# A change to a kernel

A Trainium2 kernel in raw Bass. Each change is traced through the code before it is run; then its result is given, and at the end why.

## The inputs

From the reference program:

~~~python
D_MODEL = 1024
BATCH = 1
SEQ = 256
DEPTH = 1
HEAD_DIM = 64
DILATED_GROUPS = ((128, 1), (512, 4), (2048, 16))
N_DIL = len(DILATED_GROUPS)
HEADS_PER_GROUP = 8
N_ATTN_HEADS = N_DIL * HEADS_PER_GROUP
ATTN_WIDTH = N_ATTN_HEADS * HEAD_DIM
ATTN_OUT_WIDTH = HEADS_PER_GROUP * HEAD_DIM
ATTN_BLOCK = 128
N_REL_BUCKETS = 32
REL_MAX_DISTANCE = 2048
D_INNER = 2 * D_MODEL
SSM_HEAD_DIM = 64
N_SSM_HEADS = D_INNER // SSM_HEAD_DIM
N_SSM_GROUPS = 4
HEADS_PER_SSM_GROUP = N_SSM_HEADS // N_SSM_GROUPS
D_STATE = 128
CONV_WIDTH = 4
SSD_CHUNK = 128
XBC_WIDTH = D_INNER + 2 * N_SSM_GROUPS * D_STATE
N_BRANCHES = 2
D_FF = -(-8 * D_MODEL // (3 * 256)) * 256
IN_PROJ_WIDTH = 3 * ATTN_WIDTH + D_INNER + XBC_WIDTH + N_SSM_HEADS + N_BRANCHES * D_MODEL
EPS = 1e-6
DEPTH_2 = 4
GRID_W = 64
CTX_LEN = 256
N_MIXERS = 3
D_FF_2 = 4 * D_MODEL
GLA_HEADS = 4
GLA_KEY_DIM = D_MODEL // 2
GLA_VAL_DIM = D_MODEL
GLA_DK = GLA_KEY_DIM // GLA_HEADS
GLA_DV = GLA_VAL_DIM // GLA_HEADS
def setup_inputs(seed=0):
    out = dict(first_inputs(seed))
    for name, value in second_inputs(seed + 1).items():
        if name != "x":
            out[name + "_2"] = value
    return out
def setup_inputs(seed=0):
    import zlib
    import numpy as np
    out = dict(_drawn_inputs(seed))
    spreads = {}
    factors = {'norm1_w': 2.782,
     'conv_b': 3.427,
     'ssm_norm_w': 4.72,
     'norm2_w': 3.795,
     'g_norm_mix_2': 5.091,
     'g_norm_mlp_2': 3.401,
     'gla_b_g_2': 4.261,
     'gla_g_head_2': 8.0,
     'conv_b_pw1_2': 43.289,
     'conv_b_dw_2': 37.326,
     'conv_ln_g_2': 43.538,
     'conv_ln_b_2': 178.795,
     'conv_b_pw2_2': 64.0,
     'attn_g_q_2': 28.379,
     'attn_g_k_2': 25.991,
     'd_skip': 2.9}
    for name, (base, spread) in spreads.items():
        noise = np.random.default_rng([zlib.crc32(name.encode()), seed]).standard_normal(out[name].shape)
        drawn = base * np.exp(spread * noise) if base else spread * noise
        out[name] = __import__('jax').numpy.asarray(drawn.astype(out[name].dtype))
    for name, factor in factors.items():
        out[name] = (out[name] * factor).astype(out[name].dtype)
    return out
~~~

## The kernel

This version passes the check below. Parts that the changes do not touch are left out, as marked.

~~~python
from contextlib import ExitStack
import numpy as np
import concourse.bass as bass
from concourse import mybir
F32 = mybir.dt.float32
F32R = mybir.dt.float32r
ALU = mybir.AluOpType
ACT = mybir.ActivationFunctionType
AX = mybir.AxisListType
P = 128
D = 1024
KC = D // P
S = 256
T2 = 2 * S
# ... lines 15 to 27 left out
HD = 64
GROUP_HEADS = 8
DILATIONS = (1, 4, 16)
NG = len(DILATIONS)
# ... lines 32 to 41 left out
FC = FF // P
XC = XBC // P
LAYERS = 4
FF2 = 4 * D
GH = 4
DV = 256
GCH = 64
# ... lines 49 to 59 left out
VEC, NVEC = layout([
# ... lines 61 to 65 left out
CST, NCST = layout([("ident", P), ("ones", P), ("tri", P), ("blocks", P), ("causal", GCH), ("anticausal", GCH),
                    ("restart", T2), ("stripe", 32), ("heads", 4 * VGROUPS), ("one_row", 31 + VGROUPS)])
def constants():
# ... lines 69 to 92 left out
    mask = np.zeros((NG, 384), np.float32)
    for g, dil in enumerate(DILATIONS):
        ok = (dist >= 0) & (dist % dil == 0) & (dist // dil <= P)
        mask[g] = np.where(ok, 0.0, NEG)
# ... lines 97 to 105 left out
    half = HD // 2
# ... lines 107 to 115 left out
class Role:
    def __init__(self, eng, sems):
        self.eng, self.sems, self.n = eng, sems, {}
    def value(self, key):
        return self.n.get(key, 0)
    def next(self, name, k=1, key=None):
        key = key or "w " + name
        self.n[key] = self.n.get(key, 0) + k
        return self.sems[name], self.value(key)
    def made(self, name, k=1):
        self.n["m " + name] = self.n.get("m " + name, 0) + k
        return self.sems[name], k
    def answered(self, made, taken):
        return self.sems[taken], self.value("m " + made)
    def own(self, name):
        return self.sems[name], self.value("m " + name)
SEMS = (["raw_loaded%d" % i for i in range(RAW)] + [
# ... lines 133 to 135 left out
    "dve_step", "act_step", "norm_input", "square_ready", "square_summed", "sum_ready", "stat_read", "rstd_ready",
    "gate_ready", "rel_rows", "cin_ready", "conv_ready", "xbc_ready",
    "scores_ready", "piece_ready", "fill_taken", "z_sig", "z_gated", "logits_taken", "neg_max", "exp_ready", "recip_ready", "probs_ready", "turned_ready",
    "turned_taken", "values_ready",
# ... lines 140 to 146 stand in the diff
    "norm_ready", "norm_copied", "head_squares", "heads_summed", "qstat_read", "qn_ready", "rot_ready", "rot_taken"])
def unit_plan():
    u = []
# ... lines 150 to 228 left out
    rows = {"attn_branch": 4, ("ffn_out", 2): FC - 2 * KC}.get(what, KC)
# ... lines 230 to 244 left out
def place(nc, ctx):
# ... lines 246 to 248 left out
    b.vec = sb(ctx, "vec", [P, NVEC])
    b.cst = sb(ctx, "cst", [P, NCST])
# ... lines 251 to 254 left out
    b.part = [sb(ctx, f"part{i}", [P, T2]) for i in range(4)]
    b.rstd = sb(ctx, "rstd", [P, T2])
# ... lines 257 to 261 left out
    b.small = sb(ctx, "small", [P, 64])
# ... lines 263 to 269 left out
            b.bias = [sb(st, "bias", [P, 2 * NG, S])[:], b.x[:, 0:2 * NG, S:T2]]
# ... lines 271 to 275 left out
            b.turned = sb(st, "turned", [P, 4 * NG, P])
# ... lines 277 to 294 left out
    b.xn = [sb(ctx, f"xn{n}", [P, KC, T2], F32R) for n in ("hi", "lo")]
# ... lines 296 to 300 left out
    with ExitStack() as st:
        b.gqk = sb(st, "gqk", [P, 2 * GH, T2])
        b.gv = sb(st, "gv", [P, 4, D])
        b.silu = sb(st, "silu", [P, KC, T2])
        b.go = sb(st, "go", [P, 4, DV])
        b.g1 = sb(st, "g1", [48, T2])
        b.wg2 = sb(st, "wg2", [48, 512])
        two = lambda name, shape: [[sb(st, f"{name}{i}{j}", shape) for j in range(2)] for i in range(2)]
        b.ends, b.att = two("ends", [P, 8]), two("att", [P, 4, GCH])
        b.qb0 = [sb(st, f"qb{i}", [P, T2]) for i in range(2)]
        b.kdt0 = [sb(st, f"kdt{i}", [P, 4, P]) for i in range(2)]
        b.gs2 = [[b.sg[i][:, j * DV:(j + 1) * DV] for j in range(2)] for i in range(2)]
# ... lines 313 to 324 left out
    b.bank = [ctx.enter_context(nc.psum_tensor(f"bank{i}", [P, 512], F32)) for i in range(8)]
# ... lines 326 to 335 left out
    return sum(len(turned_groups(qt)) for _, qt in PAIRS)
# ... lines 337 to 353 left out
def gated_queries(b, h, d):
    return b.gqk[:, h, :] if d else b.qb0[h % 2][:]
def turned_keys(b, h, d):
    return b.gqk[:, GH + h, :].rearrange("p (a t) -> p a t", t=P) if d else b.kdt0[h % 2][:]
def asked(i):
    return S if i == LAYERS - 1 else T2
def decay_buffers(b, h, d):
# ... lines 361 to 366 stand in the diff
def paired(i, which):
    return i < LAYERS - 1 or which == 0
HEADS_OF_BLOCK = ((8, 9), (0, 1), (2, 3), (4, 5), (6, 7))
# ... lines 370 to 389 left out
    sp.dma_start(b.cst[:, o:o + w], dram["cst"][:, o:o + w]).then_inc(R.sems["first_loaded"], 16)
    sp.dma_start(b.vec[:, 0:KC], dram["vec"][:, 0:KC]).then_inc(R.sems["first_loaded"], 16)
# ... lines 392 to 406 left out
                sp.wait_ge(R.sems["chunk_taken"], 2 * at[("mlp_in", block[0][1] - 1), 0] + 2)
# ... lines 408 to 412 left out
            sp.dma_start(b.vec[:, KC:NVEC], dram["vec"][:, KC:NVEC]).then_inc(R.sems["params_loaded"], 16)
            sp.dma_start(b.cst[:, 0:o], dram["cst"][:, 0:o]).then_inc(R.sems["params_loaded"], 16)
            sp.dma_start(b.cst[:, o + w:NCST], dram["cst"][:, o + w:NCST]).then_inc(R.sems["params_loaded"], 16)
# ... lines 416 to 424 left out
def products(nc, b, R, pe, ring):
    mm = nc.tensor.matmul
    g = {"chunks": 0, "unit": 0, "norms": 0, "mods": 0}
    split, plain, at = places(ring)
    bank = b.bank
    cst = lambda name: b.cst[:, CST[name][0]:CST[name][0] + CST[name][1]]
    ident, ones, tri = cst("ident"), cst("ones"), cst("tri")
    def three(out, w, x, first, last):
        (wh, wl), (xh, xl) = w, x
        mm(out, wh, xh, start=first, stop=False)
        mm(out, wh, xl, start=False, stop=False)
        return mm(out, wl, xh, start=False, stop=last)
    def unit(x, t, kc=KC, k0=0, tokens_out=False, fresh=False, single=False,
# ... lines 438 to 443 left out
        for c in range(1 if single else 2):
            both = 2 if single else 1
# ... lines 446 to 470 left out
        made = lambda n: 2 if single and not n else 1
# ... lines 472 to 493 left out
    def slow_unit(x, t):
        s = g["unit"] % SPL
        pe.wait_ge(*R.next("lo_ready"))
        for c in range(2):
            R.next("chunk_taken")
            pe.wait_ge(R.sems["chunk_taken"], g["chunks"] - 1)
            for k in range(KC):
                last = three(bank[2 + c][:, 0:t], [w[s][:, k, c * P:(c + 1) * P] for w in (b.whi, b.wlo)],
                             [h[:, k, 0:t] for h in x], k == 0, k == KC - 1)
                if k == KC - 1:
                    last.then_inc(*R.made("chunk_ready"))
                    g["chunks"] += 1
                if k % 2:
                    yield
        g["unit"] += 1
    def mods(layer, n, bank_of_sums, first):
        for _ in range(n):
# ... lines 511 to 530 left out
        place, size, groups = together(m)
# ... lines 532 to 574 left out
    def keep_on(n, out):
        for _ in range(n):
            mm(out[:, :], ones, cst("restart"), start=True, stop=True)
# ... lines 578 to 587 left out
    pe.wait_ge(R.sems["dve_step"], 3)
    zeros = b.cond[:].rearrange("p k s -> p (k s)")
    for _ in range(8):
# ... lines 591 to 596 left out
        last = mm(bank[4][:, 0:S], ones, half_of(b.sg, c), start=False, stop=(c == KC // 2 - 1))
    last.then_inc(*R.made("sum_ready"))
    g["norms"] += 1
    for _ in range(18):
        mm(bank[7][:, 0:P], ones, ones, start=True, stop=True)
    unit(b.xn1, S, fresh=True, halves=True)
# ... lines 603 to 608 left out
        last = mm(bank[(4, 6, 7)[gr]][0:GROUP_HEADS, 0:384], b.relb[:, gr * GROUP_HEADS:(gr + 1) * GROUP_HEADS],
                  b.rel[:, 0:384], start=True, stop=True)
    last.then_inc(*R.made("rel_rows"))
    stage(6, b.xn1, S)
    stage(6, b.xn1, S, tokens_out=True)
    pe.wait_ge(R.sems["chunk_taken"], 2 * at["z"])
# ... lines 615 to 633 left out
        for _ in range(n):
# ... lines 635 to 650 left out
    def values(n):
        j, qt = PAIRS[n]
        pe.wait_ge(R.sems["turned_taken"], sum(len(turned_groups(q)) for _, q in PAIRS[:n + 1]))
        if qt == 0 and j:
            pe.wait_ge(R.sems["part_ready"], KC + j)
        tiles = [(gr, kt) for gr in range(NG) for kt in range(qt + 1)]
        for i, (gr, kt) in enumerate(tiles):
            for odd in range(2):
                base, col = HD * odd, (gr * GROUP_HEADS + 2 * j + odd) * HD
                last = mm(bank[5][base:base + HD, qt * P:(qt + 1) * P], b.v[:, kt, col:col + HD],
                          b.turned[:, odd * len(tiles) + i, :], start=(i == 0), stop=(i == len(tiles) - 1))
                if i == len(tiles) - 1:
                    last.then_inc(*R.made("values_ready"))
    def turn(n):
        j, qt = PAIRS[n]
        for group in turned_groups(qt):
            m = R.value("m turned_ready")
            if m >= 2:
                pe.wait_ge(R.sems["turned_taken"], m - 1)
            for i, (odd, gr, kt) in enumerate(group):
                pe.wait_ge(R.sems["exp_ready"], 2 * n + odd + 1)
                last = nc.tensor.transpose(bank[m % 2][:, i * P:(i + 1) * P],
                                           b.logits[n % 2][:, odd, gr, kt * P:(kt + 1) * P], ident)
            last.then_inc(*R.made("turned_ready"))
# ... lines 675 to 702 left out
    stage(4, b.ao, S, kc=4, fresh=True)
    stage(12, b.xn1, S)
    stage(1, b.xn1, S, tokens_out=True)
    pe.wait_ge(R.sems["chunk_taken"], 2 * at["gates"])
# ... lines 707 to 755 left out
        last = mm(bank[6][:, ct * 64 + 32:ct * 64 + 64], ones, b.dt[:, 2, ct, :], start=True, stop=True)
    last.then_inc(*R.made("sums_ready"))
    for gr in range(SSM_G):
        last = nc.tensor.transpose(bank[7][:, gr * P:(gr + 1) * P], b.bc[:, gr, 0:P], ident)
# ... lines 760 to 789 left out
    stage(1, b.big, S, fresh=True)
    group_sum(3)
    stage(3, b.big, S)
    stage(4, b.big, S, k0=KC, fresh=True)
    stage(4, b.big, S, fresh=True)
# ... lines 795 to 797 left out
        stage(n, b.xn1, S, fresh=(p == 0))
        stage(4, b.big, S, kc=n, fresh=True)
# ... lines 800 to 812 left out
    def gla(i, t):
        last_layer = i == LAYERS - 1
        gate_bank, turn_bank, o_bank = bank[4], bank[5], bank[6:8]
        def gate_input(h, d):
            if d or h:
                pe.wait_ge(*R.answered("zg_ready", "z_ready"))
                pe.wait_ge(*R.answered("att_ready", "att_taken"))
            mm(gate_bank[:, :], b.wg2[32 * d:32 * d + 16, h * P:(h + 1) * P], b.g1[32 * d:32 * d + 16, :],
               start=True, stop=True).then_inc(*R.made("zg_ready"))
        def weights(h, d):
            z, kd, eb, kb, cum = decay_buffers(b, h, d)
            pe.wait_ge(*R.next("kd_ready"))
            if d or h:
                pe.wait_ge(*R.answered("kdt_ready", "kdt_taken"))
                pe.wait_ge(*R.answered("att_ready", "att_taken"))
            for tt in range(4):
                last = nc.tensor.transpose(turn_bank[:, tt * P:(tt + 1) * P], kd[:, tt * P:(tt + 1) * P], ident)
            last.then_inc(*R.made("kdt_ready"))
            qb = gated_queries(b, h, d)
            for n in range(asked(i) // GCH):
                half = 64 * (n % 2)
                last = mm(gate_bank[half:half + 64, (n // 2) * GCH:(n // 2 + 1) * GCH],
                          kb[:, n * GCH:(n + 1) * GCH], qb[:, n * GCH:(n + 1) * GCH], start=True, stop=True)
            last.then_inc(*R.made("att_ready"))
        def turn(h, c, tiles, out):
# ... lines 838 to 848 stand in the diff
        pe.wait_ge(R.sems["chunk_taken"], 2 * at[("gla_qk", i // 3)])
        stage(2, b.xn, asked(i), beside=first_gates, ahead=1)
        stage(2, b.xn, T2)
        stage(4, b.xn, T2, tokens_out=True, beside=first_weights)
        for _ in slow_unit(b.xn, t):
# ... lines 854 to 864 stand in the diff
                half = [64 * (n[d] % 2) for d in range(2)]
# ... lines 866 to 880 stand in the diff
                if s:
                    pe.wait_ge(*R.next("s_taken", 2))
                if s < 7:
# ... lines 884 to 894 stand in the diff
                        pe.wait_ge(*R.next("o_taken"))
                    else:
                        pe.wait_ge(*R.next("ot_taken"))
                    turn(h - 1, s - 1, range(t // P), turn_bank)
                if ahead and s in (3, 7):
# ... lines 900 to 906 stand in the diff
                    turn(h, s - 5, range(2, 4), (turn_bank, gate_bank)[s - 5])
                next(beside, None)
                if ahead and s == 3:
                    gate_input(h + 1, 1)
            for _ in beside:
                pass
        pe.wait_ge(R.sems["chunk_taken"], 2 * at[("gla_out", i // 3)])
# ... lines 914 to 920 stand in the diff
        stage(2, b.xn, t)
    def conv():
        def depthwise(k):
            pe.wait_ge(R.sems["chunk_taken"], 2 * (at["pw1"] + k + 1))
# ... lines 925 to 946 left out
        stage(8, b.xn, T2, between=join_before, beside=depthwise_before, ahead=2)
# ... lines 948 to 963 left out
        for _ in first_units(b.xn, (T2, T2)):
# ... lines 965 to 1001 left out
        def turn(n):
            tiles = 4 if PAIR_STEPS[n][1] < 2 else 2
            if n:
                pe.wait_ge(R.sems["turned_taken"], turned_before + turns_by(n - 1) - (tiles == 2))
            for odd in range(2):
                pe.wait_ge(R.sems["exp_ready"], exps_before + 2 * n + odd + 1)
                if odd and n and n % 4 == 0:
                    pe.wait_ge(R.sems["norm_copied"], norms_before + n // 4)
                out = bank[TURNED_BANKS[odd if tiles == 4 else 0]]
                o = odd * S if tiles == 2 else 0
                for i in range(tiles):
                    last = nc.tensor.transpose(out[:, o + i * P:o + (i + 1) * P],
                                               b.prob[n % 2][odd][:, i * P:(i + 1) * P], ident)
                if odd or tiles == 4:
                    last.then_inc(*R.made("turned_ready"))
# ... lines 1017 to 1019 left out
        def values(n):
            j, qt = PAIR_STEPS[n]
            tiles = range(4) if qt < 2 else range(2, 4)
            pe.wait_ge(R.sems["turned_taken"], turned_before + turns_by(n))
            if n % 4 == 0 and j >= 2:
                pe.wait_ge(R.sems["part_lo"], parts_before + j - 1)
            for i, kt in enumerate(tiles):
                for odd in range(2):
                    base = HD * odd
                    last = mm(bank[VALUE_BANKS[j % 2]][base:base + HD, qt * P:(qt + 1) * P],
                              b.av[:, kt, (j // 2) * HD:(j // 2 + 1) * HD], turned_exps(b, n, odd)[:, i, :],
                              start=(i == 0), stop=(i == len(tiles) - 1))
            last.then_inc(*R.made("values_ready"))
        def heads_and_scores(_):
            heads_before(5)
            pe.wait_ge(R.sems["chunk_taken"], 2 * at["att_v"])
# ... lines 1036 to 1038 left out
        stage(2, b.xn, T2, beside=heads_before, ahead=2)
        stage(3, b.xn, T2, beside=lambda k: heads_before(2 + k))
        stage(1, b.xn, T2, tokens_out=True, between=heads_and_scores)
# ... lines 1042 to 1052 left out
                pe.wait_ge(R.sems["chunk_taken"], 2 * at["att_out"])
# ... lines 1054 to 1061 left out
        stage(4, b.xn, T2, fresh=True)
# ... lines 1063 to 1095 left out
def splits_and_functions(nc, b, R, act, ring):
    fn = nc.scalar.activation
    g = {"unit": 0, "taken": 0, "part": 0}
    blocks, plain, at = places(ring)
    bank = b.bank
    def tables():
        nc.scalar.preload_act_table_set("natural_log_exp_and_others")
# ... lines 1103 to 1108 left out
        rows, cols = used(ring[pos][0])
        nc.scalar.copy(b.whi[u % SPL][:, rows, cols], b.raw[pos % RAW][:, rows, cols]).then_inc(*R.made("hi_ready"))
        g["unit"] += 1
    def split_half(half):
        u = g["unit"]
        pos = blocks[u]
        rows = slice(half * KC // 2, (half + 1) * KC // 2)
        if half == 0:
            act.wait_ge(R.sems[f"raw_loaded{pos % RAW}"], 16 * (pos // RAW + 1))
            if u >= SPL:
                act.wait_ge(*R.next("chunk_ready", 2, "hl_free"))
        nc.scalar.copy(b.whi[u % SPL][:, rows, :], b.raw[pos % RAW][:, rows, :]) \
            .then_inc(*R.made("hi_ready" if half else "half_ready"))
        g["unit"] += half
    def part(dst, src=None, width=None, by_chunk=None):
# ... lines 1124 to 1126 left out
            act.wait_ge(R.sems["chunk_taken"], by_chunk)
# ... lines 1128 to 1133 left out
        act.wait_ge(R.sems["chunk_taken"], R.value("evac") + (-2))
# ... lines 1135 to 1149 left out
    def taken_squares(t, half=True, tabled=False):
# ... lines 1151 to 1157 left out
                act.wait_ge(R.sems["chunk_taken"], R.value("evac"))
                square(2 * k + c, b.x[:, 2 * k + c, 0:t], t)
        return body
    def rstd(t, width, ahead=True):
# ... lines 1162 to 1172 left out
    act.wait_ge(R.sems["dve_step"], 2)
# ... lines 1174 to 1193 left out
    for n, (j, qt) in enumerate(PAIRS):
# ... lines 1195 to 1197 left out
        for odd in range(2):
            col = 2 * (n % 2) + odd
            L = b.logits[n % 2][:, odd, :, 0:nk]
# ... lines 1201 to 1241 left out
    ab = b.dt[:, 1, :, :]
    fn(ab, ab, ACT.Exp, scale=-1.0).then_inc(*R.made("act_step"))
    act.wait_ge(*R.own("act_step"))
    fn(ab, ab, ACT.Ln, bias=1.0).then_inc(*R.made("dt_log"))
# ... lines 1246 to 1272 left out
        fn(r, r, ACT.Exp, scale=-0.5).then_inc(*R.made("rstd_ready"))
# ... lines 1274 to 1323 left out
    stage(8, branches, made=2)
    for c in range(6, KC):
        part(b.big[0][:, c, :], width=S)
    stage(4, taken_squares(S, half=False))
    tables()
    rstd(S, D, ahead=False)
# ... lines 1330 to 1337 left out
    def inverse(dst, src, bias, taken="act_step"):
        fn(dst, src, ACT.Ln, bias=bias, scale=1.0 / D).then_inc(*R.made(taken))
        act.wait_ge(*R.own(taken))
        return fn(dst, dst, ACT.Exp, scale=-0.5)
# ... lines 1342 to 1347 left out
            act.wait_ge(R.sems["chunk_taken"], R.value("evac"))
# ... lines 1349 to 1396 left out
    def gla(i, t):
        last_layer = i == LAYERS - 1
        def log_gate(h, d):
            z, ab, eb, enb, cum = decay_buffers(b, h, d)
            act.wait_ge(*R.next("z_ready"))
            fn(ab, z, ACT.Abs).then_inc(*R.made("act_step"))
            act.wait_ge(*R.own("act_step"))
            fn(ab, ab, ACT.Exp, scale=-1.0).then_inc(*R.made("act_step"))
            act.wait_ge(*R.own("act_step"))
            fn(ab, ab, ACT.Ln, bias=1.0).then_inc(*R.made("zlog_ready"))
        def decays(h, d):
            z, ab, eb, enb, cum = decay_buffers(b, h, d)
            act.wait_ge(*R.next("cum_ready"))
            fn(eb, cum, ACT.Exp, scale=1.0 / 16).then_inc(*R.made("expb_ready"))
# ... lines 1411 to 1419 stand in the diff
            at = 4 * h + 2 * half
            for tt in range(2):
                fn(b.modrow[:], bank[6 + half][:, tt * DV:(tt + 1) * DV], ACT.Square,
                   accum_out=b.small[:, at + tt:at + tt + 1]).then_inc(*R.made("act_step"))
                act.wait_ge(*R.own("act_step"))
            fn(b.small[:, 16 + at:18 + at], b.small[:, at:at + 2], ACT.Ln, bias=b.small[:, 63:64], scale=1.0 / DV) \
                .then_inc(*R.made("act_step"))
            act.wait_ge(*R.own("act_step"))
            fn(b.small[:, 32 + at:34 + at], b.small[:, 16 + at:18 + at], ACT.Exp, scale=-0.5) \
                .then_inc(*R.made("act_step"))
            act.wait_ge(*R.own("act_step"))
            for tt in range(2):
                last = fn(b.go[:, 2 * half + tt, :], bank[6 + half][:, tt * DV:(tt + 1) * DV], ACT.Identity,
                          scale=b.small[:, 32 + at + tt:33 + at + tt])
            last.then_inc(*R.made("o_taken"))
        def output_gate(k, c):
            chunk()
            fn(b.silu[:, 2 * k + c, 0:t], bank[2 + c][:, 0:t], ACT.Sigmoid).then_inc(*R.made("gate_ready"))
        def gated_parts(c, n, waits):
            for fc in range(c, c + n):
                act.wait_ge(*R.next("ot_taken", waits if fc == c else 1))
                nc.scalar.copy(b.xn[0][:, fc, 0:t], b.silu[:, fc, 0:t]).then_inc(*R.made("part_hi"))
                g["part"] += 1
# ... lines 1443 to 1455 stand in the diff
        split()
# ... lines 1457 to 1463 stand in the diff
                output_norm(h - 1, 0)
            if ahead:
                log_gate(h + 1, 0)
                decays(h + 1, 0)
                split_half(0)
                split_half(1)
                turned(h + 1, 0)
            else:
# ... lines 1472 to 1479 stand in the diff
                output_gate(h + 1, 0)
                turned(h + 1, 1)
                output_gate(h + 1, 1)
# ... lines 1483 to 1487 left out
        stage(4, taken_squares(t, half=not last_layer), ahead=True)
# ... lines 1489 to 1507 left out
        stage(8, glu, ahead=True)
# ... lines 1509 to 1532 left out
        stage(4, taken_squares(T2, tabled=True), ahead=True)
    def attention():
# ... lines 1535 to 1550 left out
        def exponent(n):
# ... lines 1552 to 1556 left out
            for odd in range(2):
                col = 2 * (n % 2) + odd
                fn(b.prob[n % 2][odd][:, 0:nk], bank[SCORE_BANKS[n % 2][odd]][:, 0:nk], ACT.Exp,
                   bias=b.small[:, 20 + col:21 + col], scale=HD ** -0.5,
# ... lines 1561 to 1700 left out
def vectors(nc, b, R, dve, ring):
# ... lines 1702 to 1706 left out
    def vec(name, c=0, w=1):
        o = VEC[name][0]
        if isinstance(c, int):
            return b.vec[:, o + c:o + c + w]
        return b.vec[:, bass.ds(c + o, w)]
    def cst(name):
        return b.cst[:, CST[name][0]:CST[name][0] + CST[name][1]]
# ... lines 1714 to 1717 left out
    def step(ins):
        ins.then_inc(*R.made("dve_step"))
        dve.wait_ge(*R.own("dve_step"))
# ... lines 1721 to 1727 left out
    def split_half(half, told=None):
        u = g["unit"]
        rows = slice(half * KC // 2, (half + 1) * KC // 2)
        dve.wait_ge(*R.next("hi_ready" if half else "half_ready"))
        ins = ttn(b.wlo[u % SPL][:, rows, :], b.raw[blocks[u] % RAW][:, rows, :], b.whi[u % SPL][:, rows, :],
                  ALU.subtract)
        if half:
            ins.then_inc(*R.made("lo_ready"))
        elif told:
            ins.then_inc(*R.made(told))
        g["unit"] += half
# ... lines 1739 to 2123 left out
    def norm_mod(i, which, t):
# ... lines 2125 to 2142 left out
        for c in range(KC):
            p = part(t)
            for s, o in streams(t):
                sc = 2 * (which * KC + c) + s
                scale = scales[:, c:c + 1] if i == 0 and which == 0 and s == 0 else b.modg[i % 2][:, sc:sc + 1]
# ... lines 2148 to 2177 left out
    def gla(i, t):
        last_layer = i == LAYERS - 1
        gi = i // 3
# ... lines 2181 to 2183 left out
        def log_gate(h, d):
            z, ab, eb, enb, cum = decay_buffers(b, h, d)
            dve.wait_ge(*R.next("zg_ready"))
            sct(z, bank[4][:], vec("gla_b", (gi * 2 + d) * GH + h), None, ALU.add).then_inc(*R.made("z_ready"))
        def sum_gates(h, d):
            z, ab, eb, enb, cum = decay_buffers(b, h, d)
            dve.wait_ge(*R.next("zlog_ready"))
            step(stt(z, z, 0.0, ab, ALU.min, ALU.subtract))
            way = lambda a: a if d == 0 else a[:, ::-1]
# ... lines 2193 to 2195 left out
            c3 = cum.rearrange("p (n t) -> p n t", t=GCH)
            ttn(z.rearrange("p (n t) -> p n t", t=GCH), c3[:, :, END[d]:END[d] + 1].to_broadcast([P, 8, GCH]),
                c3, ALU.subtract).then_inc(*R.made("gaps_ready"))
        def decay(h, d):
            z, kd, eb, kb, cum = decay_buffers(b, h, d)
            t = asked(i)
            q, k = b.gqk[:, h, :], b.gqk[:, GH + h, :]
            dve.wait_ge(*R.next("expb_ready"))
            ttn(gated_queries(b, h, d)[:, 0:t], q[:, 0:t], eb[:, 0:t], ALU.mult).then_inc(*R.made("dve_step"))
            cp(b.ends[h % 2][d][:].unsqueeze(2),
               eb.rearrange("p (n t) -> p n t", t=GCH)[:, :, END[d]:END[d] + 1]).then_inc(*R.made("dve_step"))
            dve.wait_ge(*R.next("expb_ready"))
# ... lines 2208 to 2213 stand in the diff
            both, second = [a[:, 0:tiles, :] for a in b.att[h % 2]]
            last = ttn((both, second)[d], bank[4][:, 0:tiles * GCH].rearrange("p (a t) -> p a t", t=GCH),
                       cst("causal" if d == 0 else "anticausal").unsqueeze(1).to_broadcast([P, tiles, GCH]), ALU.mult)
# ... lines 2217 to 2219 left out
            last.then_inc(*R.made("att_taken"))
        def update(h, s, d):
            n = [[4, 5, 6, 7, 0, 1, 2, 3], [7, 6, 5, 4, 3, 2, 1, 0]][d][s]
            dve.wait_ge(*R.next("s_ready"))
            new, old = b.gs2[d][(s + 1) % 2], b.gs2[d][s % 2]
            if s == 0:
                cp(new, bank[d][:, 0:DV]).then_inc(*R.made("s_taken"))
            else:
# ... lines 2228 to 2238 stand in the diff
        def take_gate(k, c):
            chunk()
            dve.wait_ge(*R.next("gate_ready"))
            r = b.silu[:, 2 * k + c, 0:t]
            ttn(r, bank[2 + c][:, 0:t], r, ALU.mult).then_inc(*R.made("chunk_taken"))
        END = (GCH - 1, 0)
        def qk(k):
            for c in range(2):
                chunk()
# ... lines 2248 to 2253 stand in the diff
                sum_gates(0, k - 1)
        def vtake(k):
            for c in range(2):
                chunk()
                cp(b.gv[:, 2 * c:2 * c + 2, k * UC:(k + 1) * UC], bank_of(c)[:].rearrange("p (a n) -> p a n", a=2)) \
# ... lines 2259 to 2275 stand in the diff
                    for d in range(2):
                        update(h, s, d)
                if s == 0:
# ... lines 2279 to 2295 left out
                elif s == 4:
                    if ahead:
                        log_gate(h + 1, 1)
                    split_half(1)
# ... lines 2300 to 2312 stand in the diff
                    g["taken"] += 1
        for c in range(2):
            gate_output(GH - 1, c, 0, S, bank[5 - c])
        stage(4, add_gated(i, 2, t), ahead=True)
    def conv(i):
        for c in range(KC):
            for o in (0, PADT + S):
                nc.vector.memset(b.u[:, c, :, o:o + PADT], 0.0).then_inc(*R.made("dve_step"))
        dve.wait_ge(*R.own("dve_step"))
# ... lines 2322 to 2620 left out
~~~

## The check

Each version is built for the chip and then run in the instruction-level simulator with its race detector on. The run must end, and the outputs must be finite and agree with the reference within bounds. A version can fail by a data race, a semaphore race, a deadlock, NaN or inf, wrong values, a read of memory that it has not written, or a refusal by the build. The simulator fills memory that was never written with NaN and refuses most reads of bytes that still belong to an earlier tile. The race detector takes semaphore waits and drains, with what follows from them, as order. Queue order serves between TensorE's matmuls and transposes, except in the row-tile case below; on another engine it does not order a compute instruction's write after an earlier compute instruction's read, whatever the distance. It also counts as data races, when nothing orders them, two engines on one PSUM bank and 32-partition quadrant, reads included; two matmuls from different row tiles of one tiling mode into one bank and quadrant; and two Pool instructions in which different Q7 cores both read or both write the same 16 partitions, the cores being counted from each operand's start partition. A wait on an engine's compute instruction covers its earlier compute instructions. Most reads of SBUF or PSUM bytes last written under another tensor's name are refused, padding included.

## Change 1, to the kernel above

~~~diff
--- before.py
+++ after.py
@@ -140,7 +140,7 @@
     "y_gated", "gates_used", "dt_abs", "dt_log", "dta_ready", "sums_ready", "xs_turned", "xs_taken", "b_turned", "b_taken",
     "toend_in", "toend_exp", "toend_ready", "state_ready", "state_taken", "cb_ready", "cb_taken",
     "spread_ready", "gap_ready", "decay_ready", "spread_exp", "mix_ready", "y_ready", "y_taken",
-    "zg_ready", "z_ready", "zlog_ready", "cum_ready", "expb_ready", "gaps_ready", "kd_exp", "kd_ready",
+    "zg_ready", "z_ready", "bias_turned", "zlog_ready", "cum_ready", "expb_ready", "gaps_ready", "kd_exp", "kd_ready",
     "kdt_ready", "kdt_taken", "att_ready", "att_taken", "s_ready", "s_taken", "o_ready", "o_taken",
     "ot_ready", "ot_taken", "tapw_ready", "strips_ready", "strips_taken", "strips_joined",
     "dw_based", "dw_ready", "mean_summed", "mean_ready", "mean_taken", "centred", "ln_ready",
@@ -361,6 +361,15 @@
     if (h, d) == (0, 1):
         return [b.silu[:, KC - 1 - n, :] for n in range(5)]
     return [a[:] for a in b.part] + [b.rstd[:]]
+def closing_buffers(b, d):
+    if d:
+        lat = lambda n: b.silu[:, n, S:T2]
+        two = lambda n: b.silu[:, n:n + 2, S:T2]
+        return two(0), two(2), two(4), lat(6), lat(7)
+    two = lambda a: a[:].rearrange("p (a t) -> p a t", a=2)
+    return two(b.part[0]), two(b.part[1]), two(b.rstd), b.part[2][:, 0:S], b.part[3][:, 0:S]
+def closing_gate_bank(b, d):
+    return b.bank[7 if d else 4]
 def join_bank(k):
     return 4 if k < KC - 2 else k - (KC - 2)
 OUT_ROWS = (1, 3)
@@ -838,11 +847,80 @@
             for tt in tiles:
                 last = nc.tensor.transpose(out[:, tt * P:(tt + 1) * P], b.go[:, tt, c * P:(c + 1) * P], ident)
             last.then_inc(*R.made("ot_ready"))
+        def closing_gates(h, d):
+            mm(closing_gate_bank(b, d)[:, :], b.wg2[32 * d:32 * d + 16, h * P:(h + 1) * P],
+               b.g1[32 * d:32 * d + 16, :], start=True, stop=True).then_inc(*R.made("zg_ready"))
+        def closing_weights(h):
+            if h >= 2:
+                pe.wait_ge(*R.next("ot_taken", 2))
+            for d in range(2):
+                z, kd, cum, eb, kb = closing_buffers(b, d)
+                pe.wait_ge(*R.next("kd_ready"))
+                for tt in range(4):
+                    last = nc.tensor.transpose((turn_bank, closing_gate_bank(b, 1))[d][:, tt * P:(tt + 1) * P],
+                                               kd[:, tt // 2, tt % 2 * P:(tt % 2 + 1) * P], ident)
+                last.then_inc(*R.made("kdt_ready"))
+            for d in range(2):
+                kb, qb = closing_buffers(b, d)[4], gated_queries(b, h, d)
+                for n in range(S // GCH):
+                    half, o = 64 * (n % 2), 2 * GCH * d + n // 2 * GCH
+                    last = mm(gate_bank[half:half + 64, o:o + GCH],
+                              kb[:, n * GCH:(n + 1) * GCH], qb[:, n * GCH:(n + 1) * GCH], start=True, stop=True)
+            last.then_inc(*R.made("att_ready"))
+        def closing_scan():
+            for h in range(GH):
+                ahead = h + 1 < GH
+                beside = slow_unit(b.xn, t) if ahead else iter(())
+                out = bank[6]
+                values = lambda rows, a: b.gv[rows, a, h * DV:(h + 1) * DV]
+                for d in range(2):
+                    pe.wait_ge(R.sems["kdt_taken"], R.value("m kdt_ready") + (d - 1))
+                    for a in (2, 3):
+                        last = mm(bank[d][:, 0:DV], turned_keys(b, h, d)[:, a, :], values(slice(0, P), a),
+                                  start=(a == 2), stop=(a == 3))
+                    last.then_inc(*R.made("s_ready"))
+                pe.wait_ge(*R.answered("att_ready", "att_taken"))
+                if ahead:
+                    for d in range(2):
+                        closing_gates(h + 1, d)
+                    next(beside)
+                    next(beside)
+                for j in range(4):
+                    n = (j, 3 - j)
+                    rows = [slice(64 * (n[d] % 2), 64 * (n[d] % 2) + 64) for d in range(2)]
+                    place = [out[rows[d], n[d] // 2 * DV:(n[d] // 2 + 1) * DV] for d in range(2)]
+                    if j > 1:
+                        for d in range(2):
+                            mm(place[d], b.att[h % 2][0][rows[d], n[d] // 2, :], values(rows[d], n[d] // 2),
+                               start=False, stop=False)
+                    pe.wait_ge(*R.next("s_taken", 2))
+                    if h and j == 0:
+                        pe.wait_ge(*R.next("o_taken"))
+                    if j < 3:
+                        for d in range(2):
+                            mm(bank[d][:, 0:DV], turned_keys(b, h, d)[rows[d], n[d] // 2, :],
+                               values(rows[d], n[d] // 2), start=True, stop=True).then_inc(*R.made("s_ready"))
+                    for d in range(2):
+                        last = mm(place[d], gated_queries(b, h, d)[:, n[d] * GCH:(n[d] + 1) * GCH],
+                                  b.gs2[d][j % 2], start=(j == 0), stop=(j == 3))
+                    if j == 3:
+                        last.then_inc(*R.made("o_ready"))
+                    if h and j == 1:
+                        for c in range(2):
+                            turn(h - 1, c, range(2), turn_bank[:, c * S:(c + 1) * S])
+                    for _ in range(2 if j < 2 else 1):
+                        next(beside, None)
+                if ahead:
+                    assert next(beside, None) is None
+                    closing_weights(h + 1)
         def first_gates(k):
             if k < 2:
-                gate_input(0, k)
+                (closing_gates if last_layer else gate_input)(0, k)
         def first_weights(k):
-            if 1 <= k < 3:
+            if last_layer:
+                if k == 1:
+                    closing_weights(0)
+            elif 1 <= k < 3:
                 weights(0, k - 1)
         behind_norm(i, 0, T2, (T2, asked(i)), single=True)
         pe.wait_ge(R.sems["wg2_loaded"], 16 * (i // 3 + 1))
@@ -854,11 +932,11 @@
             pass
         pe.wait_ge(R.sems["chunk_taken"], 2 * at[("gla_r", i // 3)])
         CHUNK = ((4, 5, 6, 7, 0, 1, 2, 3), (7, 6, 5, 4, 3, 2, 1, 0))
-        for h in range(GH):
+        if last_layer:
+            closing_scan()
+        for h in () if last_layer else range(GH):
             ahead = h + 1 < GH
             beside = slow_unit(b.xn, t) if ahead else iter(())
-            if last_layer and h:
-                keep_on(2, bank[0])
             pe.wait_ge(*R.answered("kdt_ready", "kdt_taken"))
             for s in range(8):
                 n = [CHUNK[d][s] for d in range(2)]
@@ -866,15 +944,14 @@
                 vv = [b.gv[half[d]:half[d] + 64, n[d] // 2, h * DV:(h + 1) * DV] for d in range(2)]
                 out = [o_bank[n[d] // 4][half[d]:half[d] + 64, (n[d] // 2 % 2) * DV:(n[d] // 2 % 2 + 1) * DV]
                        for d in range(2)]
-                with_o = s >= 4 or not last_layer
-                opens = s == 4 or (s == 1 and not last_layer)
+                opens = s in (1, 4)
                 if s == 1:
                     pe.wait_ge(*R.answered("att_ready", "att_taken"))
                     if ahead:
                         gate_input(h + 1, 0)
-                    if h and with_o:
+                    if h:
                         pe.wait_ge(*R.next("o_taken"))
-                if s % 4 > 1 and with_o:
+                if s % 4 > 1:
                     for d in range(2):
                         mm(out[d], b.att[h % 2][0][half[d]:half[d] + 64, n[d] // 2, :], vv[d],
                            start=False, stop=False)
@@ -884,11 +961,11 @@
                     for d in range(2):
                         mm(bank[d][:, 0:DV], turned_keys(b, h, d)[half[d]:half[d] + 64, n[d] // 2, :], vv[d],
                            start=True, stop=True).then_inc(*R.made("s_ready"))
-                if s and with_o:
+                if s:
                     for d in range(2):
                         last = mm(out[d], gated_queries(b, h, d)[:, n[d] * GCH:(n[d] + 1) * GCH],
                                   b.gs2[d][s % 2], start=opens, stop=(s % 4 == 3))
-                if s % 4 == 3 and with_o:
+                if s % 4 == 3:
                     last.then_inc(*R.made("o_ready"))
                 if h and s in (1, 2):
                     if s == 1:
@@ -900,7 +977,7 @@
                     if h and s == 3:
                         pe.wait_ge(*R.next("ot_taken"))
                     weights(h + 1, s // 4)
-                if not ahead and not last_layer and s in (5, 6):
+                if not ahead and s in (5, 6):
                     if s == 5:
                         pe.wait_ge(*R.next("o_taken"))
                         pe.wait_ge(*R.next("ot_taken"))
@@ -914,7 +991,7 @@
         for k in first_units(b.xn, (t, t), tail=2):
             if k == OUT_ROWS[last_layer]:
                 pe.wait_ge(*R.next("o_taken"))
-                pe.wait_ge(*R.next("ot_taken", 1 if last_layer else 2))
+                pe.wait_ge(*R.next("ot_taken", 2))
                 for c in range(2):
                     turn(GH - 1, c, range(2), (turn_bank, gate_bank)[c])
         pe.wait_ge(*R.next("ot_taken", 2))
@@ -1411,9 +1488,28 @@
             fn(enb[:, 0:asked(i)], cum[:, 0:asked(i)], ACT.Exp, scale=-1.0 / 16).then_inc(*R.made("expb_ready"))
             act.wait_ge(*R.next("gaps_ready"))
             fn(z, z, ACT.Exp, scale=1.0 / 16).then_inc(*R.made("kd_exp"))
+        def closing_log_gate(h, d):
+            z, ab, cum, eb, enb = closing_buffers(b, d)
+            act.wait_ge(*R.next("zg_ready"))
+            o = d * GH + h
+            x = closing_gate_bank(b, d)[:].rearrange("p (a t) -> p a t", a=2)
+            fn(z, x, ACT.Relu, bias=b.small[:, 48 + o:49 + o], scale=-1.0).then_inc(*R.made("act_step"))
+            fn(ab, x, ACT.Abs, bias=b.small[:, 48 + o:49 + o], scale=-1.0).then_inc(*R.made("act_step"))
+            act.wait_ge(*R.own("act_step"))
+            fn(ab, ab, ACT.Exp, scale=-1.0).then_inc(*R.made("act_step"))
+            act.wait_ge(*R.own("act_step"))
+            fn(ab, ab, ACT.Ln, bias=1.0).then_inc(*R.made("zlog_ready"))
+        def closing_decays(h, d):
+            z, ab, cum, eb, enb = closing_buffers(b, d)
+            act.wait_ge(*R.next("cum_ready"))
+            fn(eb, cum[:, 0, :], ACT.Exp, scale=1.0 / 16).then_inc(*R.made("expb_ready"))
+            fn(enb, cum[:, 0, :], ACT.Exp, scale=-1.0 / 16).then_inc(*R.made("expb_ready"))
+            act.wait_ge(*R.next("gaps_ready"))
+            fn(z, z, ACT.Exp, scale=1.0 / 16).then_inc(*R.made("kd_exp"))
         def turned(h, d):
             act.wait_ge(*R.next("kdt_ready"))
-            nc.scalar.copy(turned_keys(b, h, d), bank[5][:].rearrange("p (a t) -> p a t", t=P)) \
+            out = closing_gate_bank(b, 1) if last_layer and d else bank[5]
+            nc.scalar.copy(turned_keys(b, h, d), out[:].rearrange("p (a t) -> p a t", t=P)) \
                 .then_inc(*R.made("kdt_taken"))
         def output_norm(h, half):
             act.wait_ge(*R.next("o_ready"))
@@ -1443,13 +1539,41 @@
         def beside_qk(k):
             R.n["evac"] += 2
             if k < 2:
-                log_gate(0, k)
+                if last_layer and k == 0:
+                    act.wait_ge(R.sems["bias_turned"], 1)
+                    R.next("zg_ready", 2 * GH)
+                (closing_log_gate if last_layer else log_gate)(0, k)
             else:
-                decays(0, k - 2)
+                (closing_decays if last_layer else decays)(0, k - 2)
         def beside_v(k):
             R.n["evac"] += 2
-            if 1 <= k < 3:
+            if last_layer and k == 1:
+                turned(0, 0)
+                turned(0, 1)
+            elif not last_layer and 1 <= k < 3:
                 turned(0, k - 1)
+        def closing_scan():
+            tables()
+            for h in range(GH):
+                ahead = h + 1 < GH
+                if h:
+                    output_norm(h - 1, 0)
+                if ahead:
+                    for d in range(2):
+                        closing_log_gate(h + 1, d)
+                    for d in range(2):
+                        closing_decays(h + 1, d)
+                        split_half(d)
+                    for c in range(2):
+                        output_gate(h + 1, c)
+                    g["taken"] += 1
+                    tables()
+                    for d in range(2):
+                        turned(h + 1, d)
+                else:
+                    split_half(0)
+                    split_half(1)
+                    gated_parts(0, 6, 1)
         stage(1, ahead=True)
         stage(4, beside_qk, skip=0)
         stage(4, beside_v)
@@ -1457,7 +1581,9 @@
         output_gate(0, 0)
         output_gate(0, 1)
         g["taken"] += 1
-        for h in range(GH):
+        if last_layer:
+            closing_scan()
+        for h in () if last_layer else range(GH):
             ahead = h + 1 < GH
             tables()
             if h:
@@ -1472,8 +1598,7 @@
                 split_half(0)
                 split_half(1)
                 gated_parts(0, 4, 1)
-            if not last_layer:
-                output_norm(h, 1)
+            output_norm(h, 1)
             if ahead:
                 log_gate(h + 1, 1)
                 decays(h + 1, 1)
@@ -2208,6 +2333,73 @@
             ttn(kb[:, 0:t], k[:, 0:t], kb[:, 0:t], ALU.mult).then_inc(*R.made("dve_step"))
             dve.wait_ge(*R.next("kd_exp"))
             ttn(kd, k, z, ALU.mult).then_inc(*R.made("kd_ready"))
+        def closing_sum_gates(h, d):
+            z, ab, cum, eb, enb = closing_buffers(b, d)
+            dve.wait_ge(*R.next("zlog_ready"))
+            step(stt(z, z, -1.0, ab, ALU.mult, ALU.subtract))
+            way = lambda a: a if d == 0 else a[:, ::-1]
+            for a, keep in enumerate((cst("restart")[:, 0:S], cst("ones")[:, 0:1].to_broadcast([P, S]))):
+                last = nc.vector.tensor_tensor_scan(way(cum[:, a, :]), keep, way(z[:, a, :]), 0.0, ALU.mult, ALU.add)
+            last.then_inc(*R.made("cum_ready"))
+            dve.wait_ge(*R.own("cum_ready"))
+            c3 = cum[:, 0, :].rearrange("p (n t) -> p n t", t=GCH)
+            ttn(z[:, 0, :].rearrange("p (n t) -> p n t", t=GCH),
+                c3[:, :, END[d]:END[d] + 1].to_broadcast([P, 4, GCH]), c3, ALU.subtract).then_inc(*R.made("dve_step"))
+            end = (S - 1) * (1 - d)
+            sct(z[:, 1, :], cum[:, 1, :], -1.0, cum[:, 1, end:end + 1], ALU.mult, ALU.add).then_inc(*R.made("gaps_ready"))
+        def closing_decay(h, d):
+            z, kd, cum, eb, kb = closing_buffers(b, d)
+            q, k = b.gqk[:, h, 0:S], b.gqk[:, GH + h, :]
+            dve.wait_ge(*R.next("expb_ready"))
+            ttn(gated_queries(b, h, d)[:, 0:S], q, eb, ALU.mult).then_inc(*R.made("dve_step"))
+            cp(b.ends[h % 2][d][:, 0:4].unsqueeze(2),
+               eb.rearrange("p (n t) -> p n t", t=GCH)[:, :, END[d]:END[d] + 1]).then_inc(*R.made("dve_step"))
+            dve.wait_ge(*R.next("expb_ready"))
+            ttn(kb, k[:, 0:S], kb, ALU.mult).then_inc(*R.made("dve_step"))
+            dve.wait_ge(*R.next("kd_exp"))
+            ttn(kd, k.rearrange("p (a t) -> p a t", a=2), z, ALU.mult).then_inc(*R.made("kd_ready"))
+        def closing_take_weights(h):
+            dve.wait_ge(*R.next("att_ready"))
+            for d, mask in enumerate(("causal", "anticausal")):
+                step(ttn(b.att[h % 2][d][:, 0:2, :],
+                         bank[4][:, 2 * GCH * d:2 * GCH * (d + 1)].rearrange("p (a t) -> p a t", t=GCH),
+                         cst(mask).unsqueeze(1).to_broadcast([P, 2, GCH]), ALU.mult))
+            both, second = [a[:, 0:2, :] for a in b.att[h % 2]]
+            ttn(both, both, second, ALU.add).then_inc(*R.made("att_taken"))
+        def closing_state(h, d):
+            dve.wait_ge(*R.next("s_ready"))
+            cp(b.gs2[d][0], bank[d][:, 0:DV]).then_inc(*R.made("s_taken"))
+        def closing_update(h, j):
+            for d in range(2):
+                n = (j, 3 - j)[d]
+                dve.wait_ge(*R.next("s_ready"))
+                dve.wait_ge(R.sems["s_taken"], R.n["m s_taken"] - 1)
+                stt(b.gs2[d][(j + 1) % 2], b.gs2[d][j % 2], b.ends[h % 2][d][:, n:n + 1], bank[d][:, 0:DV],
+                    ALU.mult, ALU.add).then_inc(*R.made("s_taken"))
+        def closing_scan():
+            for h in range(GH):
+                ahead = h + 1 < GH
+                closing_state(h, 0)
+                closing_state(h, 1)
+                closing_update(h, 0)
+                if ahead:
+                    closing_sum_gates(h + 1, 0)
+                closing_update(h, 1)
+                if h:
+                    for c in range(2):
+                        gate_output(h - 1, c, 0, S, bank[5][:, c * S:(c + 1) * S])
+                if ahead:
+                    closing_sum_gates(h + 1, 1)
+                closing_update(h, 2)
+                split_half(0)
+                if ahead:
+                    closing_decay(h + 1, 0)
+                    closing_decay(h + 1, 1)
+                    take_gate(h + 1, 0)
+                    take_gate(h + 1, 1)
+                    closing_take_weights(h + 1)
+                    g["taken"] += 1
+                split_half(1)
         def take_weights(h, d):
             dve.wait_ge(*R.next("att_ready"))
             tiles = asked(i) // P
@@ -2228,11 +2420,11 @@
                 dve.wait_ge(R.sems["s_taken"], R.n["m s_taken"] - 1)
                 stt(new, old, b.ends[h % 2][d][:, n:n + 1], bank[d][:, 0:DV], ALU.mult, ALU.add) \
                     .then_inc(*R.made("s_taken"))
-        def gate_output(h, c, o, n, turn_bank):
+        def gate_output(h, c, o, n, turned):
             dve.wait_ge(*R.next("ot_ready"))
             dve.wait_ge(*R.own("chunk_taken"))
             r = b.silu[:, 2 * h + c, o:o + n]
-            stt(r, turn_bank[:, o:o + n], vec("g_head", gi * DV // P + c), r, ALU.mult, ALU.mult) \
+            stt(r, turned[:, 0:n], vec("g_head", gi * DV // P + c), r, ALU.mult, ALU.mult) \
                 .then_inc(*R.made("ot_taken"))
             if o == 0:
                 in_place()
@@ -2248,6 +2440,10 @@
                 ch = 2 * k + c
                 scale, t = ((D // 2 // GH) ** -0.5, asked(i)) if k < 2 else (1.0, T2)
                 sct(b.gqk[:, ch, 0:t], bank_of(c)[:, 0:t], scale, None, ALU.mult).then_inc(*R.made("chunk_taken"))
+            if last_layer:
+                if 1 <= k < 3:
+                    closing_sum_gates(0, k - 1)
+                return
             if k < 2:
                 log_gate(0, k)
             if 1 <= k < 3:
@@ -2259,17 +2455,25 @@
                     .then_inc(*R.made("chunk_taken"))
             if k == 0:
                 dve.wait_ge(*R.own("chunk_taken"))
-                decay(0, 0)
-                decay(0, 1)
-            elif k < 3:
+                for d in range(2):
+                    (closing_decay if last_layer else decay)(0, d)
+            elif last_layer and k == 1:
+                closing_take_weights(0)
+            elif not last_layer and k < 3:
                 take_weights(0, k - 1)
+        if last_layer:
+            o = VEC["gla_b"][0] + 2 * gi * GH
+            sct(b.small[:, 48:48 + 2 * GH], b.vec[:, o:o + 2 * GH], -1.0, None, ALU.mult).then_inc(*R.made("bias_turned"))
         stage(1, g1take, ahead=True)
         stage(4, qk)
         stage(4, vtake)
         split()
         take_gate(0, 0)
         g["taken"] += 1
-        for h in range(GH):
+        if last_layer:
+            take_gate(0, 1)
+            closing_scan()
+        for h in () if last_layer else range(GH):
             ahead = h + 1 < GH
             for s in range(8):
                 if s < 7:
@@ -2300,13 +2504,13 @@
                 elif s == 5:
                     if ahead:
                         sum_gates(h + 1, 1)
-                    elif not last_layer:
-                        gate_output(h, 0, S, S, bank[5])
+                    else:
+                        gate_output(h, 0, S, S, bank[5][:, S:T2])
                 elif s == 6:
                     if ahead:
                         decay(h + 1, 1)
-                    elif not last_layer:
-                        gate_output(h, 1, S, S, bank[4])
+                    else:
+                        gate_output(h, 1, S, S, bank[4][:, S:T2])
                 elif ahead:
                     take_gate(h + 1, 0)
                     take_weights(h + 1, 1)
~~~

### Trace

1. Hunks in order.
 - SEMS gains "bias_turned".
 - `closing_buffers` and `closing_gate_bank` are added: d=0 uses part0, part1, rstd, part2, part3; d=1 uses silu columns S:T2 of all eight chunks; gate banks are 4 and 7.
 - TensorE gains `closing_gates`, `closing_weights`, `closing_scan` on banks 0, 1, 4, 5, 6, 7, plus slow units on 2 and 3. The old loop loses its last_layer branches, and the `ot_taken` wait inside the `first_units` loop becomes 2.
 - ScalarE gains `closing_log_gate`, `closing_decays`, a bank choice in `turned`, and `closing_scan`.
 - VectorE gains the closing functions, small[:,48:56] as negated bias, and a sliced bank argument in `gate_output`.

2. Buffer order. `closing_buffers` returns slot 2 as a pair and slots 3, 4 as S wide. For d=0 that is rstd (cum), part2 (eb), part3 (enb/kb). For d=1 it is two(4), lat(6), lat(7). ScalarE unpacks z, ab, cum, eb, enb; VectorE uses z, kd, cum, eb, kb. These agree. `ab` is read by `closing_sum_gates` and overwritten as `kd` by `closing_decay` later on the same engine, with a semaphore step between them.

3. Does silu's S:T2 half collide with gate data? `output_gate` writes `b.silu[:, 2*k+c, 0:t]`, with t = S in the last layer, and `gate_output(…,0,S…)` stays in 0:S. The halves are disjoint.

4. `zg_ready` counts. At head 0, `closing_gates(0,0)` makes 1 and `closing_gates(0,1)` makes 2. ScalarE's `R.next("zg_ready", 2*GH)` skips the 8 increments that layer 0's gla gave to VectorE's `log_gate`. With i // 3 as index, gla runs at layers 0 and 3, and layer 0 makes GH*2 = 8. ScalarE's next waits are 9 and 10. `z_ready` was made by VectorE only in `log_gate`, so in the last layer it is unused on both sides.

5. Bias: relu(-x-b) with bias small[:,48+o] = -b. The order o = d*GH+h matches `(gi*2+d)*GH+h` after the base 2*gi*GH. Then z = relu(-(x+b)), and -z - ln(1+exp(-|x+b|)) is log sigmoid. Correct. `bias_turned` is made once and ScalarE waits for 1. Small columns 48 to 55 lie beyond 32+16 = 48, where `output_norm` ends at 34+at+1 ≤ 47, and 63 is eps. Other users of small earlier than this sit behind many waits.

6. Head 0 PSUM. Does the gate for d=1 in bank 7 clash with a leftover? Bank 7 is touched by earlier norm or mods work in left-out lines; `behind_norm` stands before the stages on the same TensorE queue. Old code used bank 4 only. In old layer 3, bank 7 was used by o_bank[1] after qk began, and bank 6 likewise. Who reads bank 7 in the norm statistics is in left-out lines. Reads there precede `xn`, which the stage needs, so this is plausibly closed.
 `closing_gates(0,1)` into bank 7 has its own bank, so no wait on `z_ready` is needed.

7. `closing_weights(0)`. It waits `kd_ready`, then transposes kd0 into bank 5. For d=1 it waits `kd_ready` and writes bank 7, whose reader is `closing_log_gate(0,1)`; kd_ready for d=1 follows kd_exp after zlog_ready, which covers those reads. The attention matmuls write bank 4: both `kd_ready` waits cover the d=0 gate reads too. Columns are d*128+(n//2)*64: d=0 gives 0,64 and d=1 gives 128,192. Rows are half 0 or 64. VectorE reads `bank[4][:, 128d:128(d+1)]` as a=2, t=64. Match. The matmuls differ only in output column tile, with K = 128 throughout.
 For d=0 the keys kb 0:S are ready: `closing_decay` makes kb before kd_ready.

8. `turned_keys` for d=1 is `b.gqk[:, GH+h, :]`, overwritten by ScalarE after `kdt_ready`. Its readers are `closing_decay(h,0)` and `(h,1)` on VectorE, both before kd_ready of d=1. `turned(h,0)` writes kdt0[h%2] only. `turned(h,1)` waits the second kdt_ready, which follows the second kd_ready. Closed. `gated_queries` for d=1 is gqk[:,h,:], an in-place q*eb; the d=0 product goes first, to qb0. The ttn for d=1 writes what the earlier d=0 op read on VectorE, but `expb_ready` and `kd_exp` do not by themselves follow the d=0 read. Is a write after an earlier read ordered? Between them `closing_decay(h,1)` waits `expb_ready`, which ScalarE may have incremented long before.

9. That write-after-read is tested further. In `closing_decay(h,0)`: op A `ttn(qb0, q, eb)` reads q with `dve_step`; op D makes kd_ready. In `closing_decay(h,1)`: op A' writes q. The original `decay` at head 0 in vtake had the same pair `decay(0,0)`, `decay(0,1)` on one queue. Any order must come from a wait or an explicit drain. The d=1 expb comes after what? At head 0 ScalarE runs `closing_decays(0,0)` wholly, then `closing_decays(0,1)`. The VectorE wait on `kd_exp` (0,1) follows A'. A' waits only on `expb_ready` 3 of this head, made after kd_exp(0,0), and kd_exp waited on gaps_ready, made before A. So nothing seen after A orders A before A', unless lines 2201 to 2213 or the queue helps. Old head 0 had the same waits: old `decay(0,1)` immediately after `decay(0,0)` writes gqk[:,0,:] after the same read. Between them is `dve.wait_ge(kd_exp)` only, identical. The visible context `ttn(kb, k, kb)` then `ttn(kd, k, z)` runs likewise. 
 At head 0 nothing printed separates the new pair from the old one, so this point carries little weight.

10. `closing_scan` states. Per head TensorE makes `s_ready` 2+2·3 = 8, and VectorE takes 2 (`closing_state`) + 6. TensorE takes `s_taken` 2 at each j, 8 in all. At j=3 the last wait frees banks 0 and 1 for the next head. State indices agree: update j writes gs2[(j+1)%2], and the query matmul reads gs2[j%2].

11. Output bank 6. At j=0, n=(0,3) with start=True goes to rows 0:64 cols 0:256 and rows 64:128 cols 256:512. Each start clears its own quadrants across the bank. At j=1, n=(1,2) overwrites clear columns; at j=2 and 3 sums are added on all four places. `b.att` is applied once for each of n = 2, 1, 3, 0. Row tiles match output rows, so each quadrant sees one 64-row tile. `o_taken` at j=0 guards the overwrite. Correct.

12. Bank 5 and the turns. TensorE at j=1 runs:
 `for c in range(2): turn(h - 1, c, range(2), turn_bank[:, c * S:(c + 1) * S])`.
 Each `turn` ends with `last.then_inc(*R.made("ot_ready"))`. For h=1, c=0 fills bank 5 columns 0:256 and raises `ot_ready` by 1; c=1 fills columns 256:512 at once, with no wait between. VectorE's `gate_output(0, 0, 0, S, bank[5][:, 0:S])` does `dve.wait_ge(*R.next("ot_ready"))`, taking the first increment only, then reads bank 5 over all 128 partitions.
 Question: does anything put this read after the c=1 transposes? Before it VectorE has `closing_update(1, 1)`, whose `s_ready` comes from the j=1 state matmuls, issued before both turns. `dve.wait_ge(*R.own("chunk_taken"))` concerns VectorE itself. Nor does TensorE wait for `ot_taken` between the two turns: that wait is in `closing_weights`, later. The columns are disjoint, yet the Trainium skill's PSUM page makes a collision a matter of bank × quadrant, not address. The old loop waited `ot_taken` before its second turn; this one does not.

13. Are the `ot_ready` counts one ahead, which might close this? In layer 0 each turn makes one and each `gate_output` takes one, so they stay equal. The first wait therefore names exactly the c=0 increment. The pair repeats at h=2 and h=3.

14. Remaining places. Gate banks for h+1: bank 4 is guarded by `att_taken`, bank 7 by `kdt_taken`. Bank 5 in `closing_weights(h+1)` is guarded by two `ot_taken` for h ≥ 1. The slow unit yields 8 times: 2, 2, 2, 1, 1 make 8, and the assert sees exhaustion. The tail uses banks 5 and 4, one each, with `ot_taken` 2 for head 2's turns already counted in order: heads 0 and 1 are taken in `closing_weights(2)` and `(3)`, head 2 at the tail. No deadlock appears.

15. Weighing: the counts and arithmetic hold on the printed lines. What remains is the VectorE read of bank 5 left half against TensorE transposes into its right half, unordered on every schedule for heads 1 to 3. The forecast is a data race in the form of a PSUM bank conflict.

Verdict before the run: it fails with a data race (chance of passing: 7 in 100).

### Result

The version failed with a data race.

~~~text
PsumBankConflict: PSUM bank conflict (core 0): DVE READ(bank5) and the earlier PE WRITE(bank5) both use PSUM bank 5, partitions 0-31, and nothing orders them: the earlier instruction is PE instruction #14331 and engine DVE is only synchronized with PE instructions through #14329.
Prior Instruction I-16806 :  PE Matmult out=[dt.float32@bank5_set+384:[[512, 128], [1, 128]]] in=[dt.float32@cst_set:[[1240, 128], [1, 128]], dt.float32@go_set+384:[[1024, 128], [1, 128]]] start_tensor_calc=True stop_tensor_calc=True is_transpose=True tile_size=(128, 128) tile_position=(0, 0)  update:S[ot_ready]++1
Current Instruction I-27881 : DVE TensorScalarPtr wait:S[chunk_taken]>=486 out=[dt.float32@silu_set:[[4096, 128], [1, 256]]] in=[dt.float32@bank5_set:[[512, 128], [1, 256]], dt.float32@vec_set+828:[[830, 128], [1, 1]], dt.float32@silu_set:[[4096, 128], [1, 256]]] op0=AluOpType.mult reverse0=False op1=AluOpType.mult reverse1=False apply_transpose=False is_tensor_scalar_addr=False is_scalar_tensor_tensor=True is_tensor_tensor_scan=False negate_second_output=False  update:S[ot_taken]++1
~~~

## Trying a fix

Step 12 found this fault. DVE, synchronized through PE #14329, reads bank5 columns 0:256; #14331 is the c=1 transpose, written from column 384. The repair must put both turns before the first `gate_output` read; one VectorE wait does so and leaves the `ot_ready` counts unchanged.

~~~diff
--- before.py
+++ after.py
@@ -2387,4 +2387,5 @@
                 closing_update(h, 1)
                 if h:
+                    dve.wait_ge(R.sems["ot_ready"], R.value("w ot_ready") + 2)
                     for c in range(2):
                         gate_output(h - 1, c, 0, S, bank[5][:, c * S:(c + 1) * S])
~~~

The wait names the c=1 increment, so all four transposes precede either read of bank 5. TensorE issues both turns without needing `ot_taken`, so no cycle arises, and the two later waits in `gate_output` keep their values. The next write of bank 5 waits for two `ot_taken`. The remaining risk is a second fault in heads 2 and 3 or in the left-out tail of ScalarE, where `gated_parts` now covers six chunks. Chance of passing: 80 in 100.

The patched version passed the check.

The pass confirms that one wait for both `ot_ready` increments orders the reads of bank 5; the patched version was not run on a chip. It cures the fault. The sentence that the repair "must put both turns before the first `gate_output` read" is too strict: a TensorE wait for the first `ot_taken` between the two turns, as the old loop had, would order the accesses as well. The patch gives up only the overlap of the c = 0 read with the c = 1 transposes, which one bank forbids. The forecast puts the six chunks in a "left-out tail", but `gated_parts(0, 6, 1)` stands printed in ScalarE's `closing_scan`.

## Why change 1 failed

The rule that decides the case, in the check's text and the Trainium skill's PSUM page, goes by bank and 32-partition quadrant, so disjoint columns do not help. If the accesses overlapped on a chip, that page says `PSUM_COLLISION` is raised and colliding reads mostly return wrong data (not run). Before the change `pe.wait_ge(*R.next("ot_taken"))` stood between the two turns.

The trace in hindsight. Step 12 decided it, with 13 confirming that no spare count helped. Step 9, "Between them is `dve.wait_ge(kd_exp)` only", is false: three waits stand between the read and the write, the second `expb_ready`, `kd_exp`, then the d=1 `expb_ready`. It also doubts "lines 2201 to 2213", which are all printed in the kernel. Step 11, "each quadrant sees one 64-row tile", is false: the query matmuls contract all 128 partitions, and only the `b.att` ones use 64 rows. Step 6 rests on left-out lines and "plausibly", and its "bank 7 was used by o_bank[1]" in old layer 3 is false: there `with_o` held only for s >= 4, whose chunks 0 to 3 all go to bank 6. Step 5's "34+at+1" is a slip: the last column that `output_norm` uses is 33+at, at most 47, so its conclusion stands. The pass of the patched version shows that the checker objects neither to the doubt of steps 8 and 9 nor to bank 7 or bank 6; it settles nothing there for a chip.

To carry over. When a consumer wait between two outputs that share a PSUM bank is dropped, check that the reading engine's accesses and the writing engine's are still ordered wherever they share a 32-partition quadrant of that bank, even if the columns are disjoint: either the first read waits for the last write, or the later write waits for that read.
